# A change to a kernel

A Trainium2 kernel in raw Bass. Each change is traced through the code before it is run; then its result is given, and at the end why.

## The inputs

From the reference program:

~~~python
D_MODEL = 1024
BATCH = 1
SEQ = 1024
DEPTH = 1
N_MIXERS = 2
N_ATTN_LAYERS = (DEPTH + N_MIXERS - 1) // N_MIXERS
N_SSM_LAYERS = DEPTH // N_MIXERS
ATTN_HEAD_DIM = 64
ATTN_HEADS = D_MODEL // ATTN_HEAD_DIM
Q_BLOCK = 128
SSM_EXPAND = 2
SSM_D_INNER = SSM_EXPAND * D_MODEL
SSM_HEAD_DIM = 64
SSM_HEADS = SSM_D_INNER // SSM_HEAD_DIM
SSM_GROUPS = 8
SSM_STATE = 128
SSM_CONV = 4
SSM_CHUNK = 128
SSM_XBC = SSM_D_INNER + 2 * SSM_GROUPS * SSM_STATE
FFN_DIM = 2816
FFN_CONV = 3
PLE_DIM = 256
LN_EPS = 1e-5
RMS_EPS = 1e-5
DEEPNORM_ALPHA = (2 * DEPTH) ** 0.25
DEEPNORM_BETA = (8 * DEPTH) ** -0.25
RET_HEADS = 4
RET_HEAD_DIM = D_MODEL // 2 // RET_HEADS
RET_WIDTH = RET_HEADS * RET_HEAD_DIM
RET_CHUNK = 128
DN_HEADS = 4
DN_HEAD_DIM = D_MODEL // 2 // DN_HEADS
DN_WIDTH = DN_HEADS * DN_HEAD_DIM
DN_CHUNK = 64
CONV_WIDTH = 4
ROPE_THETA = 10000.0
N_GROUPS = 4
EXPERTS_PER_GROUP = 8
N_EXPERTS = N_GROUPS * EXPERTS_PER_GROUP
TOP_K = 2
D_EXPERT = D_MODEL // 2
N_MOD = 6
def setup_inputs(seed=0):
    out = dict(first_inputs(seed))
    for name, value in second_inputs(seed + 1).items():
        if name != "x":
            out[name + "_2"] = value
    return out
def setup_inputs(seed=0):
    import zlib
    import numpy as np
    out = dict(_drawn_inputs(seed))
    spreads = {}
    factors = {'ffn_conv_b': 3.982,
     'ple_b_gate': 8.0,
     'norm1_w_2': 3.395,
     'dn_norm_w_2': 6.807,
     'norm2_w_2': 2.821,
     'b_group_2': 8.701,
     'b_expert_2': 8.0,
     'final_norm_w_2': 26.423}
    for name, (base, spread) in spreads.items():
        noise = np.random.default_rng([zlib.crc32(name.encode()), seed]).standard_normal(out[name].shape)
        drawn = base * np.exp(spread * noise) if base else spread * noise
        out[name] = __import__('jax').numpy.asarray(drawn.astype(out[name].dtype))
    for name, factor in factors.items():
        out[name] = (out[name] * factor).astype(out[name].dtype)
    return out
~~~

## The kernel

This version passes the check below. Parts that the changes do not touch are left out, as marked.

~~~python
import itertools
from contextlib import ExitStack
import numpy as np
import concourse.bass as bass
from concourse import mybir
F32 = mybir.dt.float32
F32R = mybir.dt.float32r
BF16 = mybir.dt.bfloat16
I32 = mybir.dt.int32
U32 = mybir.dt.uint32
ALU = mybir.AluOpType
ACT = mybir.ActivationFunctionType
AX_X = mybir.AxisListType.X
ds = bass.ds
P = 128
T = 1024
D = 1024
TT = T // P
DT = D // P
HALF = 512
# ... lines 21 to 30 left out
MH = 4
# ... lines 32 to 48 left out
TWO_PI = 2.0 * np.pi
PI2_A = 6.28125
PI2_B = float(np.float32(np.round((TWO_PI - PI2_A) * 2.0 ** 21) / 2.0 ** 21))
PI2_C = TWO_PI - PI2_A - PI2_B
ROUND = 1.5 * 2.0 ** 23
MASKED = -(2.0 ** 100)
def group(pe, out, operands):
    last = len(operands) - 1
    for n, (stationary, moving) in enumerate(operands):
        ins = pe.matmul(out, stationary, moving, start=(n == 0), stop=(n == last))
    return ins
def split_group(pe, out, operands, start=True, stop=True):
    last = 3 * len(operands) - 1
    n = 0
    for (s_high, s_low), (m_high, m_low) in operands:
        for stationary, moving in ((s_high, m_high), (s_high, m_low), (s_low, m_high)):
            ins = pe.matmul(out, stationary, moving, start=start and n == 0, stop=stop and n == last)
            n += 1
    return ins
THIN = 32
TILES = P // THIN
FCHUNK = T // TILES
# ... lines 71 to 80 left out
SCALE = HD ** -0.5
# ... lines 82 to 84 left out
GROUP_AT = (0,) + tuple(itertools.accumulate(GROUP_SIZE))
# ... lines 86 to 88 left out
def stage_attention(nc, d, m):
    with ExitStack() as ctx:
        def sb(name, shape, dt=F32):
            return ctx.enter_context(nc.sbuf_tensor(name, shape, dt))
        def sem(name):
            return nc.alloc_semaphore(name)
        x_high, x_low = sb("x0T_high", [P, DT, T], F32R), m.x_low
        w_raw = sb("qkv_raw", [P, DT, P])
        w_high, w_low = sb("qkv_high", [P, 3, DT, P], F32R), sb("qkv_low", [P, 3, DT, P], F32R)
# ... lines 98 to 127 left out
        scored, maxed, exped, inverted, normed = (sem(n) for n in (
# ... lines 129 to 132 left out
        ps = m.ps
        block = ctx.enter_context(nc.Block())
# ... lines 135 to 215 left out
        def _(pe):
# ... lines 217 to 222 left out
            def piece(u, n):
                p, g = u // TT, PIECE_GROUP[n]
                part = n - GROUP_AT[g]
# ... lines 226 to 423 left out
        def _(act):
            def qk_copy(p, j, h, bank):
                return act.activation(qk[:, p % 2, j, h * HALF:(h + 1) * HALF], ps[:, bank, :], ACT.Copy,
                                      scale=(SCALE if j == 0 else 1.0))
# ... lines 428 to 443 left out
            def exponent(u, head):
# ... lines 445 to 452 left out
                act.activation(probs[:, u % 2, head, 0:width], scores_at(u, head)[:, 0:width], ACT.Exp,
                               bias=top[:, c:c + 1], accum_out=total[:, c:c + 1]).then_inc(exped, 1)
# ... lines 455 to 506 left out
        ins = pe.transpose(ps[:, bank + k // 4, (k % 4) * P:(k % 4 + 1) * P], rows[:, k * P:(k + 1) * P],
                           ident)
# ... lines 509 to 562 left out
def stage_attention_out(nc, d, m):
    with ExitStack() as ctx:
        def sb(name, shape, dt=F32):
            return ctx.enter_context(nc.sbuf_tensor(name, shape, dt))
        def sem(name):
            return nc.alloc_semaphore(name)
# ... lines 569 to 575 left out
        ps = m.ps
        block = ctx.enter_context(nc.Block())
        @block.sync
        def _(sp):
            for t in range(TT):
                sp.dma_start(m.res[:, t, :], d["x"][:, t, :]).then_inc(row_loaded[t], 16)
                if t == 0:
                    sp.dma_start(norm.g[:], d["ln_mix_g"].partition_broadcast(P)).then_inc(ln_loaded, 16)
                    sp.dma_start(norm.b[:], d["ln_mix_b"].partition_broadcast(P)).then_inc(ln_loaded, 16)
            sp.dma_start(m.w_up[:], d["ffn_w_up"][0]).then_inc(m.up_loaded, 16)
            for t in range(TT):
                sp.wait_ge(norm.shifted, t + 1)
                sp.dma_start(d["x1_rows"][:, t, :], m.res[:, t, :]).then_inc(spilled, 16)
            sp.wait_ge(spilled, 16 * TT)
# ... lines 590 to 606 left out
        def _(dve):
            def low(t):
                c = slice(t * P, (t + 1) * P)
                dve.wait_ge(high_done, t + 1)
                dve.tensor_tensor(m.x_low[:, :, c], two_banks(ps, 4 + 2 * (t % 2)),
                                  m.x_high[:, :, c].bitcast(F32), ALU.subtract).then_inc(low_done, 1)
# ... lines 613 to 627 left out
        def _(act):
            for t in range(TT + 2):
                if t < TT:
                    norm.on_scalar(act, t)
                if t >= 2:
                    act.wait_ge(x_turned, t - 1)
                    act.activation(m.x_high[:, :, (t - 2) * P:(t - 1) * P], two_banks(ps, 4 + 2 * (t % 2)),
                                   ACT.Copy).then_inc(high_done, 1)
        @block.gpsimd
        def _(pool):
            split_up(pool, m, 0)
            pool.wait_ge(ln_loaded, 32)
            for t in range(TT):
                norm.on_pool(pool, m.res[:, t, :], t)
# ... lines 642 to 652 left out
def stage_ffn_up(nc, d, m):
    with ExitStack() as ctx:
        def sb(name, shape, dt=F32):
            return ctx.enter_context(nc.sbuf_tensor(name, shape, dt))
        def sem(name):
            return nc.alloc_semaphore(name)
        TAPS = 3
        w, w_high, w_low = m.w_up, m.w_up_high, m.w_up_low
        taps = sb("ffn_taps", [P, FT, TAPS])
        bias = sb("ffn_bias", [P, FT])
        conv = sb("ffn_conv", [P, 2, T])
        gate = sb("ffn_gate", [P, 2, T])
        taps_loaded = sem("taps_loaded")
        loaded, w_split, multiplied = m.up_loaded, m.w_up_split, m.up_multiplied
        tap2, tap1, tap0, gelued = sem("up_tap2"), sem("up_tap1"), sem("up_tap0"), sem("up_gelued")
        gated = [sem("up_gated0"), sem("up_gated1")]
        ps = m.ps
        block = ctx.enter_context(nc.Block())
# ... lines 671 to 675 left out
        def _(sp):
            sp.dma_start(taps[:], d["ffn_taps"]).then_inc(taps_loaded, 16)
            sp.dma_start(bias[:], d["ffn_bias"]).then_inc(taps_loaded, 16)
            def load(c):
                sp.wait_ge(w_split[1], c)
                sp.dma_start(w[:], d["ffn_w_up"][c]).then_inc(loaded, 16)
            with sp.Fori(0, FT // 2 - 1) as i:
                load(2 * i + 1)
                load(2 * i + 2)
            load(FT - 1)
            for s in range(2):
                sp.dma_start(m.w_down[:, s], d["ffn_w_down"][s]).then_inc(m.down_loaded[s], 16)
        @block.gpsimd
        def _(pool):
            with pool.Fori(0, FT // 2 - 1) as i:
                split_up(pool, m, 2 * i + 1)
                split_up(pool, m, 2 * i + 2)
            split_up(pool, m, FT - 1)
# ... lines 694 to 707 left out
        def _(act):
            act.wait_ge(taps_loaded, 32)
            with act.Fori(0, FT // 2) as i:
                for s in range(2):
# ... lines 712 to 714 left out
                    act.activation(conv[:, s, :], g_of(s), ACT.Identity, bias=bias[:, ds(c, 1)],
                                   scale=taps[:, ds(c, 1), TAPS - 1]).then_inc(tap2, 1)
# ... lines 717 to 735 left out
class PerLayerInput:
    STEPS = DT * N_MOD
# ... lines 738 to 743 left out
        self.d, self.m, self.ps = d, m, m.ps
        self.w, self.wp, self.pT, self.bg, self.z, self.c, self.wa, self.nw, self.square = m.ple_tiles
        self.loaded = [sem(f"ple_loaded{n}") for n in range(NH)]
        self.p_loaded, self.rows_loaded, self.c_loaded = sem("ple_p_loaded"), sem("ple_rows_loaded"), sem("c_loaded")
        self.a_loaded = [sem(f"ada_loaded{n}") for n in range(N_MOD)]
        self.ada = [sem(f"ada_step{n}") for n in range(N_MOD)]
        self.summed, self.biased, self.gated, self.scaled, self.added = (
            sem("ple_" + n) for n in ("summed", "biased", "gated", "scaled", "added"))
# ... lines 752 to 778 left out
    def on_tensor(self, pe, turn, turned_out):
# ... lines 780 to 785 left out
        for t in range(TT):
            rows = slice(t * P, (t + 1) * P)
# ... lines 788 to 844 left out
    def on_vector(self, dve):
# ... lines 846 to 857 left out
        def norm_scale(j):
            scale = self.m.mod[:, (3 * j + 1) * D:(3 * j + 2) * D]
# ... lines 860 to 882 left out
def stage_ffn_down_and_input(nc, d, m):
    with ExitStack() as ctx:
        def sb(name, shape, dt=F32):
            return ctx.enter_context(nc.sbuf_tensor(name, shape, dt))
        def sem(name):
            return nc.alloc_semaphore(name)
# ... lines 889 to 891 left out
        w_high, w_low = sb("w_down_high", [P, 2, D], F32R), sb("w_down_low", [P, 2, D], F32R)
        h_high, h_low = sb("h_high", [P, 2, HALF], F32R), sb("h_low", [P, 2, HALF], F32R)
        norm = Norm(sb, sem, "ln2")
        loaded = m.down_loaded
        w_high_done, w_split, h_high_done, h_split, multiplied = (two("down_" + n) for n in (
            "w_high_done", "w_split", "h_high_done", "h_split", "multiplied"))
        g_loaded, summed, added = sem("ln2_loaded"), sem("down_summed"), sem("down_added")
        x_turned, x_turned_out = sem("x2_turned"), sem("x2_turned_out")
        x1_loaded = sem("down_x1_loaded")
        ps = m.ps
# ... lines 902 to 904 left out
        block = ctx.enter_context(nc.Block())
        def feature_read(eng, k):
            eng.wait_ge(h_split[k % 2], PAIRS + k // 2 + 1)
        def over_features(eng, body, between=None):
# ... lines 909 to 956 left out
        def _(act):
            def high(half, s, k, before, first, last):
                if not (isinstance(before, int) and before == 0):
                    act.wait_ge(multiplied[s], before)
                act.activation(h_high[:, s], m.hT[:, at(k), half * HALF:(half + 1) * HALF]
                               .rearrange("p a t -> p (a t)"), ACT.Copy).then_inc(h_high_done[s], 1)
                act.wait_ge(loaded[s], 16 * before + 16)
                act.activation(w_high[:, s], w[:, s], ACT.Copy).then_inc(w_high_done[s], 1)
            act.dma_start(m.res[:], d["x1_rows"]).then_inc(x1_loaded, 16)
            def turn_out(t):
                act.wait_ge(x_turned, t + 1)
                act.activation(m.xT[:, :, t * P:(t + 1) * P], two_banks(ps, 2 * min(t, BACK - 1)),
                               ACT.Copy).then_inc(x_turned_out, 1)
# ... lines 970 to 984 left out
        def _(pool):
            def low(half, s, k, before, first, last):
                pool.wait_ge(w_high_done[s], before + 1)
                pool.tensor_tensor(w_low[:, s], w[:, s], w_high[:, s].bitcast(F32), ALU.subtract
                                   ).then_inc(w_split[s], 1)
            for _ in over_features(pool, low):
                pass
            feature_read(pool, 12)
            feature_read(pool, 11)
            ple.on_pool(pool)
        @block.tensor
        def _(pe):
            def multiply(half, s, k, before, first, last):
                pe.wait_ge(h_split[s], before + 1)
                pe.wait_ge(w_split[s], before + 1)
                for t in range(BACK):
                    for n in range(NH):
                        if first and half:
                            pe.wait_ge(added, NH * t + n + 1)
                        c, cols = slice(t * P, (t + 1) * P), slice(n * HALF, (n + 1) * HALF)
                        ins = split_group(pe, ps[:, NH * t + n, :],
                                          [((h_high[:, s, c], h_low[:, s, c]),
                                            (w_high[:, s, cols], w_low[:, s, cols]))], first, last)
                        if last and not (t == BACK - 1 and n == NH - 1):
                            ins.then_inc(summed, 1)
                ins.then_inc(multiplied[s], 1)
            def turn(t):
# ... lines 1012 to 1016 left out
                turn_tile(pe, ps, 2 * min(t, BACK - 1), m.res[:, t, :], m.ident[:]).then_inc(x_turned, 1)
# ... lines 1018 to 1021 left out
        def _(dve):
            def low(half, s, k, before, first, last):
                dve.wait_ge(h_high_done[s], before + 1)
                dve.tensor_tensor(h_low[:, s], m.hT[:, at(k), half * HALF:(half + 1) * HALF]
                                  .rearrange("p a t -> p (a t)"), h_high[:, s].bitcast(F32), ALU.subtract
                                  ).then_inc(h_split[s], 1)
            def add_back(half, t):
                for n in range(NH):
                    row = m.res[:, half * BACK + t, n * HALF:(n + 1) * HALF]
                    if t == BACK - 1 and n == NH - 1:
                        dve.wait_ge(multiplied[1], (half + 1) * FT // 2)
                    else:
                        dve.wait_ge(summed, half * (NH * BACK - 1) + NH * t + n + 1)
# ... lines 1035 to 1044 left out
            for half in over_features(dve, low, norm_between):
# ... lines 1046 to 1059 left out
def stage_modulated_norm(nc, d, m, name, second):
    with ExitStack() as ctx:
        def sb(name, shape, dt=F32):
            return ctx.enter_context(nc.sbuf_tensor(name, shape, dt))
        def sem(name):
            return nc.alloc_semaphore(name)
# ... lines 1066 to 1069 left out
            sem(name + "_" + n) for n in ("meaned", "rooted", "inverted", "scaled", "shifted"))
# ... lines 1071 to 1074 left out
        shift, scale = m.mod[:, j * D:(j + 1) * D], m.mod[:, (j + 1) * D:(j + 2) * D]
        block = ctx.enter_context(nc.Block())
        @block.scalar
        def _(act):
            act.wait_ge(meaned, 1)
            act.activation(ss[:], ss[:], ACT.Sqrt).then_inc(rooted, 1)
            for t in range(TT):
                act.wait_ge(turned, t + 1)
                act.activation(m.xT[:, :, t * P:(t + 1) * P], two_banks(m.ps, 2 * (t % 2)), ACT.Copy
                               ).then_inc(turned_out, 1)
        @block.vector
        def _(dve):
# ... lines 1087 to 1090 left out
            for t in range(TT):
# ... lines 1092 to 1096 left out
                dve.scalar_tensor_tensor(h[:, s], m.res[:, t, :], inv[:, t:t + 1], scale, ALU.mult, ALU.mult
# ... lines 1098 to 1101 left out
        def _(pe):
            for t in range(TT):
                pe.wait_ge(shifted, t + 1)
                if t >= 2:
                    pe.wait_ge(turned_out, t - 1)
                turn_tile(pe, m.ps, 2 * (t % 2), h[:, t % 2], m.ident[:]).then_inc(turned, 1)
        @block.sync
        def _(sp):
            if second:
                C = GROUPS + EXPERTS
                sp.dma_start(m.w_route[:], d["w_route"]).then_inc(m.route_loaded, 16)
                sp.dma_start(m.route_bias[:, 0:GROUPS], d["b_group"].partition_broadcast(P)
                             ).then_inc(m.route_loaded, 16)
                sp.dma_start(m.route_bias[:, GROUPS:C], d["b_expert"].partition_broadcast(P)
                             ).then_inc(m.route_loaded, 16)
                sp.dma_start(m.token_ids[:], d["token_ids"]).then_inc(m.route_loaded, 16)
                sp.dma_start(m.iota[:], d["iota"].partition_broadcast(P)).then_inc(m.route_loaded, 16)
                for t in range(TT):
                    sp.wait_ge(shifted, t + 1)
                    sp.dma_start(d["h2_rows"][t * P:(t + 1) * P, :], h[:, t % 2]).then_inc(stored[t % 2], 16)
                for s in range(2):
                    sp.wait_ge(stored[s], 16 * (TT // 2))
            else:
                for n in range(2):
                    sp.dma_start(m.w_rows[:, n], d["w_rows"][n]).then_inc(m.rows_loaded, 16)
                sp.dma_start(m.w_ab[:], d["w_ab"]).then_inc(m.rows_loaded, 16)
                sp.dma_start(d["mod_row"], m.mod[0:1, :]).then_inc(spilled, 16)
                for t in range(TT):
# ... lines 1130 to 1136 stand in the diff
            return ctx.enter_context(nc.sbuf_tensor(name, shape, dt))
        def sem(name):
            return nc.alloc_semaphore(name)
        F = MHD // 2
        w, wab = m.w_rows, m.w_ab
        ab_cols = sb("ab_cols", [P, FCHUNK])
        pos = sb("pos", [P, TT], I32)
        posf = sb("posf", [P, TT])
        freq = sb("freq", [P, F])
        angle = sb("angle", [P, TT, F])
        turns = sb("turns", [P, 2, TT, F])
        rows = sb("dn_rows", [P, 2, MH])
        ab = sb("ab", [P, TT, 2 * MH])
# ... lines 1150 to 1156 stand in the diff
            "loaded", "step", "exped", "summed", "sums_read"))
        reloaded = sem("rows_reloaded")
# ... lines 1159 to 1290 stand in the diff
NORMED = 2 * MH
def stage_retention_and_cols(nc, d, m):
    with ExitStack() as ctx:
        def sb(name, shape, dt=F32):
            return ctx.enter_context(nc.sbuf_tensor(name, shape, dt))
        def sem(name):
            return nc.alloc_semaphore(name)
        F = MHD // 2
        ROOT_AT = 6
        tables, kdecay = m.ret_tables, m.ret_kdecay
        decay, qdecay, sdecay = tables[:, 0], tables[:, 1], tables[:, 2]
        product = sb("rot_product", [P, 2, 2, MW])
        rot = sb("rot", [P, 2, MW])
        kw = sb("ret_kw", [P, MW])
        qT = sb("ret_qT", [P, MW])
        kT = sb("ret_kT", [P, MW])
        qwT = sb("ret_qwT", [P, MW])
        sT = sb("ret_sT", [P, MW])
        state = sb("ret_state", [P, MW])
        w, taps, pick, root_scale = m.w_cols, m.dn_taps, m.l2_pick, m.l2_scale
        conv = sb("dn_conv", [P, 2, T])
        square = sb("l2_square", [P, T])
        root = sb("l2_root", [2 * THIN, HALF])
        spread = sb("l2_spread", [P, 2, T])
        loaded, cols_loaded, taps_loaded, l2_loaded = m.ret_loaded, m.cols_loaded, m.taps_loaded, m.l2_loaded
# ... lines 1316 to 1318 left out
        kw_done, scored, decayed, grown, summed, o_out, shrunk, state_done = (
            sem("ret_" + n) for n in ("kw_done", "scored", "decayed", "grown", "summed", "o_out", "shrunk",
# ... lines 1321 to 1327 left out
        ps = m.ps
        rq, rk, rv = m.r_rows
        block = ctx.enter_context(nc.Block())
        def sums(c):
            return ps[:, 4 + 2 * (c % 2):6 + 2 * (c % 2), :].rearrange("p b n -> p (b n)")
        def rotate(eng, j, x, n):
            x = x[:, n, :].rearrange("p (h c f) -> p h c f", c=2, f=F)
            xc = product[:, j, 0].rearrange("p (h c f) -> p h c f", c=2, f=F)
            xs = product[:, j, 1].rearrange("p (h c f) -> p h c f", c=2, f=F)
            out = rot[:, j].rearrange("p (h c f) -> p h c f", c=2, f=F)
            if n:
                eng.wait_ge(rotated[j], 2 * n)
            for tab, to in ((m.cos, xc), (m.sin, xs)):
                row = tab[:, n:n + 1, :].unsqueeze(1).to_broadcast([P, MH, 2, F])
                eng.tensor_tensor(to, x, row, ALU.mult).then_inc(product_done[j], 1)
            eng.wait_ge(product_done[j], 2 * n + 2)
            if n:
                eng.wait_ge(turned, n)
            eng.tensor_tensor(out[:, :, 0, :], xc[:, :, 0, :], xs[:, :, 1, :], ALU.subtract
                              ).then_inc(rotated[j], 1)
            eng.tensor_tensor(out[:, :, 1, :], xs[:, :, 0, :], xc[:, :, 1, :], ALU.add
                              ).then_inc(rotated[j], 1)
        @block.sync
        def _(sp):
            for c in range(2, QKV):
                sp.wait_ge(cols_summed, c - 1)
                sp.dma_start(w[:, c % 2], d["w_cols"][c]).then_inc(cols_loaded[c % 2], 16)
            sp.wait_ge(inverted, 2)
            for h in range(2):
                sp.dma_start(d["l2_rows"][:, h * HALF:(h + 1) * HALF],
                             root[h * THIN:h * THIN + NORMED, :]).then_inc(stored, 16)
# ... lines 1359 to 1365 left out
        def _(pool):
            def keys(n):
# ... lines 1368 to 1371 left out
                pool.tensor_tensor(heads_of(kw[:]), heads_of(rot[:, 1]),
                                   kdecay[:].unsqueeze(2).to_broadcast([P, MH, MHD]), ALU.mult
                                   ).then_inc(kw_done, 1)
            pool.wait_ge(loaded, 32)
# ... lines 1376 to 1382 left out
        def _(dve):
            def taps_of(c):
                for back in range(1, TAPS):
# ... lines 1386 to 1389 left out
                    dve.scalar_tensor_tensor(conv[:, c % 2, back:T], sums(c)[:, 0:T - back],
                                             taps[:, c, TAPS - 1 - back:TAPS - back],
                                             conv[:, c % 2, back:T], ALU.mult, ALU.add).then_inc(tapped, 1)
            def weigh(n):
                dve.wait_ge(q_out, n + 1)
                if n:
                    dve.wait_ge(summed, n)
# ... lines 1397 to 1399 left out
            def grow(n):
                dve.wait_ge(summed, n + 1)
# ... lines 1402 to 1406 left out
            dve.wait_ge(loaded, 32)
            dve.wait_ge(taps_loaded, 16)
            rotate(dve, 0, rq, 0)
            for n in range(TT):
                if n == ROOT_AT:
                    dve.wait_ge(picked, 2 * NORMED)
                    dve.wait_ge(l2_loaded, 32)
                    dve.tensor_scalar(root[:], ps[0:2 * THIN, 3, :], EPS, None, ALU.add).then_inc(rooting, 1)
# ... lines 1415 to 1429 left out
        def _(act):
            def first_tap(c):
# ... lines 1432 to 1434 left out
                act.activation(conv[:, c % 2, :], sums(c), ACT.Identity, scale=taps[:, c, TAPS - 1:TAPS]
# ... lines 1436 to 1450 left out
            act.wait_ge(taps_loaded, 16)
# ... lines 1452 to 1535 left out
def stage_delta(nc, d, m):
    with ExitStack() as ctx:
        def sb(name, shape, dt=F32):
            return ctx.enter_context(nc.sbuf_tensor(name, shape, dt))
        def sem(name):
            return nc.alloc_semaphore(name)
# ... lines 1542 to 1554 left out
        loaded, shrunk, state_done = sem("dn_loaded"), sem("dn_shrunk"), sem("dn_state_done")
# ... lines 1556 to 1574 left out
        ps = m.ps
# ... lines 1576 to 1578 left out
        PIECES_PER_PAIR = 2 * GATE_CHUNKS * TT // CHUNK_PAIRS
        block = ctx.enter_context(nc.Block())
# ... lines 1581 to 1742 left out
        def _(act):
# ... lines 1744 to 1766 left out
            def scale_retention(row):
                act.wait_ge(r_inverted, 1)
                for h in range(MH):
                    ins = act.activation(m.r_norm[:, row, head(h)], m.r_norm[:, row, head(h)], ACT.Copy,
                                         scale=r_inv[:, row, h:h + 1])
# ... lines 1772 to 1821 left out
        def _(pe):
            def gate_piece(i, n):
                g, part = n // 2 + PIECES_PER_PAIR // 2 * i, n % 2
# ... lines 1825 to 1939 left out
def stage_mix_out(nc, d, m):
    with ExitStack() as ctx:
        def sb(name, shape, dt=F32):
            return ctx.enter_context(nc.sbuf_tensor(name, shape, dt))
        def sem(name):
            return nc.alloc_semaphore(name)
# ... lines 1946 to 1950 left out
        part = sb("mix_part", [P, 2, HALF])
        square = sb("norm2_square", [P, D])
        res_squared = sem("norm2_squared")
        turned, turned_out, summed, gated, added = (sem("mix_" + n) for n in (
# ... lines 1955 to 1958 left out
        ps = m.ps
        block = ctx.enter_context(nc.Block())
        @block.sync
        def _(sp):
            sp.dma_start(gate1, d["mod_row"][0, 2 * D:3 * D].partition_broadcast(P)).then_inc(gate_loaded, 16)
            for t in range(TT):
                sp.dma_start(m.res[:, t, :], d["res_rows"][:, t, :]).then_inc(res_loaded[t], 16)
            for j in (0, 1, 3, 4, 5):
                sp.dma_start(m.mod[:, j * D:(j + 1) * D],
                             d["mod_row"][0, j * D:(j + 1) * D].partition_broadcast(P)).then_inc(mod_loaded, 16)
            sp.wait_ge(mod_loaded, 80)
# ... lines 1970 to 2045 left out
def stage_route(nc, d, m):
    with ExitStack() as ctx:
        def sb(name, shape, dt=F32):
            return ctx.enter_context(nc.sbuf_tensor(name, shape, dt))
        def sem(name):
            return nc.alloc_semaphore(name)
        C = GROUPS + EXPERTS
        FAR = 64.0
        w, bias, ids, iota = m.w_route, m.route_bias, m.token_ids, m.iota
# ... lines 2055 to 2081 left out
        loaded = m.route_loaded
        summed, exped, ranked, rows_marked, blocks_marked, tabled = (sem("route_" + n) for n in (
            "summed", "exped", "ranked", "rows_marked", "blocks_marked", "tabled"))
        step = sem("route_step")
        both_ready, shifted = sem("route_both_ready"), sem("route_shifted")
        cols_summed, cols_out = sem("route_cols_summed"), sem("route_cols_out")
        ps = m.ps
        block = ctx.enter_context(nc.Block())
        SCAN = 5
        @block.sync
        def _(sp):
            for n in range(UPS):
                sp.dma_start(m.raw_up[:, n].rearrange("p (k n) -> p k n", k=2),
                             d["w13"][0, :, n // HT, 2 * (n % HT):2 * (n % HT) + 2]).then_inc(m.up_loaded[n], 16)
            for k in range(HT):
                sp.dma_start(m.raw_down[:, k], d["w2"][0, :, k]).then_inc(m.down_loaded[k], 16)
        @block.tensor
        def _(pe):
# ... lines 2100 to 2106 left out
            flat = both[:].rearrange("p t e -> p (t e)")
# ... lines 2108 to 2117 left out
        def _(act):
            act.wait_ge(cols_summed, 1)
            act.activation(log_cols[:], ps[:, 0, :], ACT.Copy).then_inc(cols_out, 1)
            act.wait_ge(shifted, 1)
            act.activation(g_exp[:], g_exp[:], ACT.Exp).then_inc(exped, 1)
            act.wait_ge(shifted, 2)
            act.activation(second[:], second[:], ACT.Exp).then_inc(exped, 1)
# ... lines 2125 to 2228 left out
def stage_experts(nc, d, m):
    with ExitStack() as ctx:
        def sb(name, shape, dt=F32):
            return ctx.enter_context(nc.sbuf_tensor(name, shape, dt))
        def sem(name):
            return nc.alloc_semaphore(name)
        def two(name):
            return [sem(name + "0"), sem(name + "1")]
        RING = 6
        gate2 = m.mod[:, 5 * D:6 * D]
        raw_up, raw_down = m.raw_up, m.raw_down
        w_high = sb("moe_w_high", [P, RING, D], F32R)
        w_low = sb("moe_w_low", [P, RING, D], F32R)
        x_high = sb("moe_x_high", [P, DT, P], F32R)
        x_low = sb("moe_x_low", [P, DT, P], F32R)
# ... lines 2244 to 2259 left out
        ps = m.ps
        block = ctx.enter_context(nc.Block())
# ... lines 2262 to 2480 left out
        def sb(name, shape, dt=F32):
            return ctx.enter_context(nc.sbuf_tensor(name, shape, dt))
        def sem(name):
            return nc.alloc_semaphore(name)
# ... lines 2485 to 2492 left out
        loaded, first, gated, added, squared, meaned, rooted, inverted, normed, stored = (
            sem("fin_" + n) for n in ("loaded", "first", "gated", "added", "squared", "meaned",
                                      "rooted", "inverted", "normed", "stored"))
        block = ctx.enter_context(nc.Block())
        @block.gpsimd
        def _(pool):
            for t in range(TT):
                s = t % DEEP
                if t >= DEEP:
                    pool.wait_ge(added, t - DEEP + 1)
                for j in range(TOP):
                    pool.indirect_dma_start(y[j][s][:], None, d["y_rows"],
                                            bass.IndirectOffsetOnAxis(ap=m.slot[:, j, t:t + 1], axis=0)
                                            ).then_inc(gathered[s], 16)
# ... lines 2507 to 2546 left out
        def _(sp):
            sp.dma_start(w[:], d["final_norm_w"].partition_broadcast(P)).then_inc(loaded, 16)
            for t in range(TT):
                sp.wait_ge(normed, t + 1)
                sp.dma_start(out[:, t, :], m.res[:, t, :]).then_inc(stored, 16)
            sp.wait_ge(stored, 16 * TT)
# ... lines 2553 to 2558 left out
    scale = MHD ** -0.5
# ... lines 2560 to 2575 left out
    return np.concatenate([np.asarray(blocks[n], np.float32) for n in CONSTS], 1)
# ... lines 2577 to 2579 left out
        m.ps = ctx.enter_context(nc.psum_tensor("ps", [P, 8, HALF], F32))
        m.consts = ctx.enter_context(nc.sbuf_tensor("consts", [P, P * len(CONSTS)], F32))
        m.consts_loaded = ctx.enter_context(nc.semaphore("consts_loaded"))
        m.ident, m.ones, m.upto, m.before, m.ahead = (
            m.consts[:, n * P:(n + 1) * P] for n in range(len(CONSTS)))
        def sb(stack, name, shape, dt=F32, side=None):
            return stack.enter_context(nc.sbuf_tensor(name, shape, dt, side=side))
# ... lines 2587 to 2604 left out
        m.x_high = sb(right, "x1T_high", [P, DT, T], F32R, "right")
        m.x_low = sb(right, "x1T_low", [P, DT, T], F32R, "right")
# ... lines 2607 to 2624 left out
        m.xT = sb(ctx, "xT", [P, DT, T], F32, "right")
# ... lines 2626 to 2629 left out
    m.cos = sb(stack, "cos", [P, TT, MHD // 2])
    m.sin = sb(stack, "sin", [P, TT, MHD // 2])
    m.dn_g, m.dn_cum, m.dn_last, m.dn_tail, m.dn_bexp, m.dn_beta = (
        sb(stack, "dn_" + name, [P, TT, MH]) for name in ("g", "cum", "last", "tail", "bexp", "beta"))
# ... lines 2634 to 2650 left out
        flat = m.res[:].rearrange("p t n -> p (t n)")
        m.r_rows = [rq, flat[:, 0:TT * MW].rearrange("p (t n) -> p t n", n=MW),
                    flat[:, TT * MW:].rearrange("p (t n) -> p t n", n=MW)]
        with ExitStack() as s2:
            sb(s2, "mod_first_kept", [P, N_MOD * D + TT])
            m.rows_loaded = s2.enter_context(nc.semaphore("rows_loaded"))
            m.w_rows = sb(s2, "w_rows", [P, 2, DT, HALF])
            m.w_ab = sb(s2, "w_ab", [P, DT, THIN])
            m.w_cols = sb(ahead, "w_cols", [P, 2, DT, P], F32, "right")
            m.ret_tables = sb(ahead, "ret_tables", [P, 3, MW], F32, "right")
            m.ret_kdecay = sb(ahead, "ret_kdecay", [P, MH], F32, "right")
            m.dn_taps = sb(ahead, "dn_taps", [P, QKV, TAPS], F32, "right")
            m.l2_pick = sb(ahead, "l2_pick", [P, NORMED, THIN], F32, "right")
            m.l2_scale = sb(ahead, "l2_scale", [2 * THIN, 1], F32, "right")
            m.cols_loaded = [ahead.enter_context(nc.semaphore(f"cols_loaded{c}")) for c in range(2)]
            m.ret_loaded, m.taps_loaded, m.l2_loaded = (
                ahead.enter_context(nc.semaphore(n)) for n in ("ret_loaded", "rc_taps_loaded", "l2_loaded"))
# ... lines 2668 to 2715 left out
    scale = np.where(np.arange(THIN) < MH, MHD ** -0.5, 1.0).astype(np.float32)
# ... lines 2717 to 2735 left out
    l2_pick, l2_scale = l2_tables()
# ... lines 2737 to 2796 left out
~~~

## The check

Each version is built for the chip and then run in the instruction-level simulator with its race detector on. The run must end, and the outputs must be finite and agree with the reference within bounds. A version can fail by a data race, a semaphore race, a deadlock, NaN or inf, wrong values, a read of memory that it has not written, or a refusal by the build. The simulator fills memory that was never written with NaN and refuses most reads of bytes that still belong to an earlier tile.

## Change 1, to the kernel above

~~~diff
--- before.py
+++ after.py
@@ -1130,7 +1130,6 @@
                     sp.dma_start(d["res_rows"][:, t, :], m.res[:, t, :]).then_inc(spilled, 16)
                 sp.wait_ge(spilled, 16 * (TT + 1))
 ROW_CHUNKS = 3
-ROW_BANKS = 6
 def stage_project_rows(nc, d, m):
     with ExitStack() as ctx:
         def sb(name, shape, dt=F32):
@@ -1150,7 +1149,11 @@
         z = sb("dn_z", [P, TT, MH])
         zmin = sb("dn_zmin", [P, TT, MH])
         soft = sb("dn_soft", [P, TT, MH])
-        summed, out = sem("rows_summed"), sem("rows_out")
+        x_high, x_low = sb("rows_x_high", [P, 2, T], F32R), sb("rows_x_low", [P, 2, T], F32R)
+        w_high, w_low = sb("rows_w_high", [P, 2, HALF], F32R), sb("rows_w_low", [P, 2, HALF], F32R)
+        x_high_done, x_split, w_high_done, w_split, multiplied, summed = (sem("rows_" + n) for n in (
+            "x_high_done", "x_split", "w_high_done", "w_split", "multiplied", "summed"))
+        out = [sem("rows_out_act"), sem("rows_out_dve")]
         ab_summed, ab_out, ab_turned, ab_done = (sem("ab_" + n) for n in ("summed", "out", "turned", "done"))
         pos_loaded, step, folded = sem("pos_loaded"), sem("angle_step"), sem("angle_folded")
         loaded, gate_step, exped, cum_summed, sums_read = (sem("dg_" + n) for n in (
@@ -1159,132 +1162,195 @@
         ps = m.ps
         shape = [P, TT, MH]
         N = TT * MH
+        STEPS = ROW_CHUNKS * DT
         block = ctx.enter_context(nc.Block())
         def flat(t):
             return t[:].rearrange("p t h -> p (t h)")
+        def evict_ready(eng, c, t):
+            if t == TT - 1:
+                eng.wait_ge(multiplied, DT * (c + 1))
+            else:
+                eng.wait_ge(summed, (TT - 1) * c + t + 1)
         @block.sync
         def _(sp):
             sp.dma_start(rows[:, 0, :], d["dt_bias"].partition_broadcast(P)).then_inc(loaded, 16)
             sp.dma_start(rows[:, 1, :], d["a_log"].partition_broadcast(P)).then_inc(loaded, 16)
             sp.dma_start(pos[:], d["positions"]).then_inc(pos_loaded, 16)
             sp.dma_start(freq[:], d["freq"].partition_broadcast(P)).then_inc(pos_loaded, 16)
-            for c in range(2):
-                sp.dma_start(m.w_cols[:, c], d["w_cols"][c]).then_inc(m.cols_loaded[c], 16)
-            sp.dma_start(m.ret_tables[:], d["ret_tables"]).then_inc(m.ret_loaded, 16)
-            sp.dma_start(m.ret_kdecay[:], d["ret_kdecay"]).then_inc(m.ret_loaded, 16)
-            sp.dma_start(m.dn_taps[:], d["dn_taps"]).then_inc(m.taps_loaded, 16)
-            sp.dma_start(m.l2_pick[:], d["l2_pick"]).then_inc(m.l2_loaded, 16)
-            sp.dma_start(m.l2_scale[:], d["l2_scale"]).then_inc(m.l2_loaded, 16)
-            sp.wait_ge(summed, TT)
+            sp.wait_ge(w_split, DT)
             sp.dma_start(w[:, 0], d["w_rows"][2]).then_inc(reloaded, 16)
+        @block.gpsimd
+        def _(pool):
+            for s in range(STEPS):
+                c, k = s // DT, s % DT
+                pool.wait_ge(w_high_done, s + 1)
+                pool.tensor_tensor(w_low[:, s % 2], w[:, c % 2, k, :], w_high[:, s % 2].bitcast(F32), ALU.subtract
+                                   ).then_inc(w_split, 1)
         @block.tensor
         def _(pe):
-            def row_tile(i):
-                n, t = i // TT, i % TT
-                if i >= ROW_BANKS:
-                    pe.wait_ge(out, i - ROW_BANKS + 1)
-                group(pe, ps[:, i % ROW_BANKS, :], [(m.xT[:, k, t * P:(t + 1) * P], w[:, n % 2, k, :])
-                                                    for k in range(DT)]).then_inc(summed, 1)
+            def tile(s, t):
+                c, k = s // DT, s % DT
+                if c and k == 0:
+                    pe.wait_ge(out[t % 2], TT // 2 * (c - 1) + t // 2 + 1)
+                part = slice(t * P, (t + 1) * P)
+                ins = split_group(pe, ps[:, t, :], [((x_high[:, s % 2, part], x_low[:, s % 2, part]),
+                                                     (w_high[:, s % 2], w_low[:, s % 2]))], k == 0, k == DT - 1)
+                if k == DT - 1 and t < TT - 1:
+                    ins.then_inc(summed, 1)
+                return ins
             pe.wait_ge(m.rows_loaded, 48)
             thin_group(pe, ps[:, 6, 0:FCHUNK], wab, m.xT, TILES).then_inc(ab_summed, 1)
-            row_tile(0)
-            pe.wait_ge(ab_out, 1)
-            for h in range(2):
-                ins = pe.transpose(ps[:, 7, h * P:(h + 1) * P], ab_cols[:, h * P:(h + 1) * P], m.ident[:])
-            ins.then_inc(ab_turned, 1)
-            for i in range(1, 6):
-                row_tile(i)
-            pe.wait_ge(gate_step, 5)
-            pe.matmul(ps[:, 6, 0:N], m.upto[:], flat(m.dn_g), start=True, stop=True)
-            pe.matmul(ps[:, 6, N:2 * N], m.ones[:], flat(m.dn_g), start=True, stop=True).then_inc(cum_summed, 1)
-            for i in range(6, 2 * TT):
-                row_tile(i)
-            pe.wait_ge(reloaded, 16)
-            for i in range(2 * TT, 3 * TT):
-                row_tile(i)
+            for s in range(STEPS):
+                pe.wait_ge(x_split, s + 1)
+                pe.wait_ge(w_split, s + 1)
+                if s == 0:
+                    for t in range(3):
+                        tile(s, t)
+                    pe.wait_ge(ab_out, 1)
+                    for h in range(2):
+                        ins = pe.transpose(ps[:, 7, h * P:(h + 1) * P], ab_cols[:, h * P:(h + 1) * P], m.ident[:])
+                    ins.then_inc(ab_turned, 1)
+                    for t in range(3, TT - 1):
+                        tile(s, t)
+                    pe.wait_ge(ab_done, 2)
+                    tile(s, TT - 1).then_inc(multiplied, 1)
+                elif s == DT:
+                    for t in range(TT - 2):
+                        tile(s, t)
+                    pe.wait_ge(out[0], TT // 2)
+                    pe.wait_ge(gate_step, 5)
+                    pe.matmul(ps[:, 6, 0:N], m.upto[:], flat(m.dn_g), start=True, stop=True)
+                    pe.matmul(ps[:, 6, N:2 * N], m.ones[:], flat(m.dn_g), start=True, stop=True
+                              ).then_inc(cum_summed, 1)
+                    tile(s, TT - 1)
+                    pe.wait_ge(sums_read, 2)
+                    tile(s, TT - 2).then_inc(multiplied, 1)
+                else:
+                    for t in range(TT):
+                        ins = tile(s, t)
+                    ins.then_inc(multiplied, 1)
         @block.scalar
         def _(act):
-            def row_copy(i):
-                act.wait_ge(summed, i + 1)
-                act.activation(m.r_rows[i // TT][:, i % TT, :], ps[:, i % ROW_BANKS, :], ACT.Copy
-                               ).then_inc(out, 1)
-            act.wait_ge(ab_summed, 1)
-            act.activation(ab_cols[:], ps[:, 6, 0:FCHUNK], ACT.Copy).then_inc(ab_out, 1)
-            row_copy(0)
-            act.wait_ge(ab_turned, 1)
-            for h in range(2):
-                act.activation(ab[:, h::2, :],
-                               ps[:, 7, h * P:(h + 1) * P].rearrange("p (j c) -> p j c", c=THIN)[:, :, 0:2 * MH],
-                               ACT.Copy).then_inc(ab_done, 1)
-            act.wait_ge(gate_step, 3)
-            act.activation(soft[:], soft[:], ACT.Exp, scale=-1.0).then_inc(exped, 1)
-            act.activation(rows[:, 1, :], rows[:, 1, :], ACT.Exp).then_inc(exped, 1)
-            act.wait_ge(exped, 1)
-            act.activation(soft[:], soft[:], ACT.Ln, bias=1.0).then_inc(exped, 1)
-            for i in range(1, 6):
-                row_copy(i)
-            act.wait_ge(sums_read, 3)
-            act.activation(m.dn_bexp[:], m.dn_cum[:], ACT.Exp).then_inc(exped, 1)
-            act.activation(m.dn_tail[:], m.dn_tail[:], ACT.Exp).then_inc(exped, 1)
-            act.activation(m.dn_last[:], m.dn_last[:], ACT.Exp).then_inc(exped, 1)
-            act.wait_ge(ab_done, 2)
-            act.activation(m.dn_beta[:], ab[:, :, MH:2 * MH], ACT.Sigmoid).then_inc(exped, 1)
-            for i in range(6, TT):
-                row_copy(i)
-            act.wait_ge(folded, 1)
-            act.activation(m.sin[:], m.sin[:], ACT.Sin)
-            act.wait_ge(folded, 2)
-            act.activation(m.cos[:], m.cos[:], ACT.Sin)
-            for i in range(TT, ROW_CHUNKS * TT):
-                row_copy(i)
+            def high(s):
+                c, k = s // DT, s % DT
+                if s >= 2:
+                    act.wait_ge(multiplied, s - 1)
+                act.activation(x_high[:, s % 2], m.xT[:, k, :], ACT.Copy).then_inc(x_high_done, 1)
+                if s == 0:
+                    act.wait_ge(m.rows_loaded, 48)
+                if s == 2 * DT:
+                    act.wait_ge(reloaded, 16)
+                act.activation(w_high[:, s % 2], w[:, c % 2, k, :], ACT.Copy).then_inc(w_high_done, 1)
+            def evict(c):
+                for t in range(0, TT, 2):
+                    evict_ready(act, c, t)
+                    act.activation(m.r_rows[c][:, t, :], ps[:, t, :], ACT.Copy).then_inc(out[0], 1)
+            for s in range(STEPS):
+                high(s)
+                if s == 1:
+                    act.wait_ge(ab_summed, 1)
+                    act.activation(ab_cols[:], ps[:, 6, 0:FCHUNK], ACT.Copy).then_inc(ab_out, 1)
+                    act.wait_ge(ab_turned, 1)
+                    for h in range(2):
+                        act.activation(ab[:, h::2, :], ps[:, 7, h * P:(h + 1) * P]
+                                       .rearrange("p (j c) -> p j c", c=THIN)[:, :, 0:2 * MH],
+                                       ACT.Copy).then_inc(ab_done, 1)
+                if s == 3:
+                    act.wait_ge(gate_step, 3)
+                    act.activation(soft[:], soft[:], ACT.Exp, scale=-1.0).then_inc(exped, 1)
+                    act.activation(rows[:, 1, :], rows[:, 1, :], ACT.Exp).then_inc(exped, 1)
+                if s == 4:
+                    act.wait_ge(exped, 1)
+                    act.activation(soft[:], soft[:], ACT.Ln, bias=1.0).then_inc(exped, 1)
+                if s == 5:
+                    act.wait_ge(ab_done, 2)
+                    act.activation(m.dn_beta[:], ab[:, :, MH:2 * MH], ACT.Sigmoid).then_inc(exped, 1)
+                if s == DT + 2:
+                    act.wait_ge(sums_read, 3)
+                    act.activation(m.dn_bexp[:], m.dn_cum[:], ACT.Exp).then_inc(exped, 1)
+                    act.activation(m.dn_tail[:], m.dn_tail[:], ACT.Exp).then_inc(exped, 1)
+                    act.activation(m.dn_last[:], m.dn_last[:], ACT.Exp).then_inc(exped, 1)
+                if s == 2 * DT + 3:
+                    act.wait_ge(folded, 1)
+                    act.activation(m.sin[:], m.sin[:], ACT.Sin)
+                    act.wait_ge(folded, 2)
+                    act.activation(m.cos[:], m.cos[:], ACT.Sin)
+                if s == DT or s == 2 * DT:
+                    evict(s // DT - 1)
+            evict(ROW_CHUNKS - 1)
         @block.vector
         def _(dve):
-            dve.wait_ge(pos_loaded, 32)
-            dve.tensor_copy(posf[:], pos[:]).then_inc(step, 1)
-            dve.wait_ge(step, 1)
-            dve.tensor_tensor(angle[:], posf[:].unsqueeze(2).to_broadcast([P, TT, F]),
-                              freq[:].unsqueeze(1).to_broadcast([P, TT, F]), ALU.mult).then_inc(step, 1)
-            dve.wait_ge(loaded, 32)
-            dve.wait_ge(ab_done, 2)
-            dve.tensor_tensor(z[:], ab[:, :, 0:MH], rows[:, 0, :].unsqueeze(1).to_broadcast(shape), ALU.add
-                              ).then_inc(gate_step, 1)
-            dve.wait_ge(gate_step, 1)
-            dve.tensor_scalar(zmin[:], z[:], 0.0, None, ALU.min).then_inc(gate_step, 1)
-            dve.wait_ge(gate_step, 2)
-            dve.scalar_tensor_tensor(soft[:], z[:], 0.0, zmin[:], ALU.max, ALU.subtract).then_inc(gate_step, 1)
-            dve.wait_ge(exped, 3)
-            dve.scalar_tensor_tensor(soft[:], z[:], 0.0, soft[:], ALU.max, ALU.add).then_inc(gate_step, 1)
-            dve.wait_ge(gate_step, 4)
-            dve.scalar_tensor_tensor(m.dn_g[:], soft[:], -1.0, rows[:, 1, :].unsqueeze(1).to_broadcast(shape),
-                                     ALU.mult, ALU.mult).then_inc(gate_step, 1)
-            dve.wait_ge(cum_summed, 1)
-            dve.tensor_copy(flat(m.dn_cum), ps[:, 6, 0:N]).then_inc(sums_read, 1)
-            dve.tensor_copy(flat(m.dn_last), ps[:, 6, N:2 * N]).then_inc(sums_read, 1)
-            dve.wait_ge(sums_read, 2)
-            dve.tensor_tensor(m.dn_tail[:], m.dn_last[:], m.dn_cum[:], ALU.subtract).then_inc(sums_read, 1)
-            dve.wait_ge(exped, 7)
-            dve.tensor_tensor(m.dn_bexp[:], m.dn_bexp[:], m.dn_beta[:], ALU.mult)
-            n = 2
-            for j, (tab, lead) in enumerate(((m.sin, 0.0), (m.cos, 0.25))):
-                k = turns[:, j]
-                dve.wait_ge(step, n)
-                dve.tensor_scalar(k, angle[:], 1.0 / TWO_PI, lead, ALU.mult, ALU.add).then_inc(step, 1)
-                dve.wait_ge(step, n + 1)
-                dve.tensor_scalar(k, k, ROUND, ROUND, ALU.add, ALU.subtract).then_inc(step, 1)
-                n += 2
-                before = angle
-                for part in (PI2_A, PI2_B, PI2_C):
+            def low(s):
+                dve.wait_ge(x_high_done, s + 1)
+                dve.tensor_tensor(x_low[:, s % 2], m.xT[:, s % DT, :], x_high[:, s % 2].bitcast(F32), ALU.subtract
+                                  ).then_inc(x_split, 1)
+            def evict(c):
+                for t in range(1, TT, 2):
+                    evict_ready(dve, c, t)
+                    dve.tensor_copy(m.r_rows[c][:, t, :], ps[:, t, :]).then_inc(out[1], 1)
+            def angle_piece(j, piece):
+                tab, lead = ((m.sin, 0.0), (m.cos, 0.25))[j]
+                k, n = turns[:, j], 2 + 6 * j
+                if piece == 0:
                     dve.wait_ge(step, n)
-                    dve.scalar_tensor_tensor(tab[:], k, -part, before[:], ALU.mult, ALU.add).then_inc(step, 1)
-                    before = tab
-                    n += 1
-                dve.wait_ge(step, n)
-                dve.tensor_scalar(tab[:], tab[:], lead * TWO_PI, float(np.float32(3.1415925)), ALU.add, ALU.min
-                                  ).then_inc(step, 1)
-                n += 1
-                dve.wait_ge(step, n)
-                dve.tensor_scalar(tab[:], tab[:], -float(np.float32(3.1415925)), None, ALU.max
-                                  ).then_inc(folded, 1)
+                    dve.tensor_scalar(k, angle[:], 1.0 / TWO_PI, lead, ALU.mult, ALU.add).then_inc(step, 1)
+                    dve.wait_ge(step, n + 1)
+                    dve.tensor_scalar(k, k, ROUND, ROUND, ALU.add, ALU.subtract).then_inc(step, 1)
+                if piece == 1:
+                    before = angle
+                    for q, part in enumerate((PI2_A, PI2_B, PI2_C)):
+                        dve.wait_ge(step, n + 2 + q)
+                        dve.scalar_tensor_tensor(tab[:], k, -part, before[:], ALU.mult, ALU.add).then_inc(step, 1)
+                        before = tab
+                if piece == 2:
+                    dve.wait_ge(step, n + 5)
+                    dve.tensor_scalar(tab[:], tab[:], lead * TWO_PI, float(np.float32(3.1415925)), ALU.add, ALU.min
+                                      ).then_inc(step, 1)
+                    dve.wait_ge(step, n + 6)
+                    dve.tensor_scalar(tab[:], tab[:], -float(np.float32(3.1415925)), None, ALU.max
+                                      ).then_inc(folded, 1)
+            for s in range(STEPS):
+                low(s)
+                if s == 1:
+                    dve.wait_ge(pos_loaded, 32)
+                    dve.tensor_copy(posf[:], pos[:]).then_inc(step, 1)
+                    dve.wait_ge(step, 1)
+                    dve.tensor_tensor(angle[:], posf[:].unsqueeze(2).to_broadcast([P, TT, F]),
+                                      freq[:].unsqueeze(1).to_broadcast([P, TT, F]), ALU.mult).then_inc(step, 1)
+                if s == 2:
+                    dve.wait_ge(loaded, 32)
+                    dve.wait_ge(ab_done, 2)
+                    dve.tensor_tensor(z[:], ab[:, :, 0:MH], rows[:, 0, :].unsqueeze(1).to_broadcast(shape), ALU.add
+                                      ).then_inc(gate_step, 1)
+                    dve.wait_ge(gate_step, 1)
+                    dve.tensor_scalar(zmin[:], z[:], 0.0, None, ALU.min).then_inc(gate_step, 1)
+                    dve.wait_ge(gate_step, 2)
+                    dve.scalar_tensor_tensor(soft[:], z[:], 0.0, zmin[:], ALU.max, ALU.subtract
+                                             ).then_inc(gate_step, 1)
+                if s == 5:
+                    dve.wait_ge(exped, 3)
+                    dve.scalar_tensor_tensor(soft[:], z[:], 0.0, soft[:], ALU.max, ALU.add).then_inc(gate_step, 1)
+                    dve.wait_ge(gate_step, 4)
+                    dve.scalar_tensor_tensor(m.dn_g[:], soft[:], -1.0, rows[:, 1, :].unsqueeze(1).to_broadcast(shape),
+                                             ALU.mult, ALU.mult).then_inc(gate_step, 1)
+                if s == DT or s == 2 * DT:
+                    evict(s // DT - 1)
+                if s == DT + 1:
+                    dve.wait_ge(cum_summed, 1)
+                    dve.tensor_copy(flat(m.dn_cum), ps[:, 6, 0:N]).then_inc(sums_read, 1)
+                    dve.tensor_copy(flat(m.dn_last), ps[:, 6, N:2 * N]).then_inc(sums_read, 1)
+                    dve.wait_ge(sums_read, 2)
+                    dve.tensor_tensor(m.dn_tail[:], m.dn_last[:], m.dn_cum[:], ALU.subtract).then_inc(sums_read, 1)
+                if s == DT + 4:
+                    dve.wait_ge(exped, 7)
+                    dve.tensor_tensor(m.dn_bexp[:], m.dn_bexp[:], m.dn_beta[:], ALU.mult)
+                if DT + 5 <= s < DT + 8:
+                    angle_piece(0, s - DT - 5)
+                if 2 * DT + 1 <= s < 2 * DT + 3:
+                    angle_piece(1, s - 2 * DT - 1)
+                if s == 2 * DT + 3:
+                    angle_piece(1, 2)
+            evict(ROW_CHUNKS - 1)
 def heads_of(ap):
     return ap.rearrange("p (h n) -> p h n", n=MHD)
 TAPS = 4
~~~

### Trace

1. Hunks in order.
 - `ROW_BANKS` is removed.
 - New SBUF tiles `rows_x_high`, `rows_x_low`, `rows_w_high`, `rows_w_low`. New semaphores `x_high_done`, `x_split`, `w_high_done`, `w_split`, `multiplied`. `out` becomes a pair.
 - `STEPS` and `evict_ready` are added.
 - Sync: the loads of `w_cols` 0 and 1, `ret_tables`, `ret_kdecay`, `dn_taps`, `l2_pick` and `l2_scale` are gone. The reload of `w[:, 0]` now waits on `w_split`.
 - A gpsimd block now makes `w_low`.
 - Tensor: k-outer accumulation in all eight banks, with the gate matmuls placed in bank 6 and the transposes in bank 7.
 - Scalar and vector: high and low splits, evictions of even and odd banks, and the gate and angle work spread over steps.

2. Operands. Each half of `rows_x_*` is 1024 × 4 bytes. The x pair takes 16 KiB and the w pair 8 KiB, so growth is 24 KiB per partition. Allocations of the surrounding scopes are left out in part, so no total can be formed. Pool reads `w` and `w_high`, both SBUF, and never PSUM. Each matmul output of `tile` is `ps[:, t, :]`, 512 fp32, one bank. The vector subtractions take SBUF inputs that both start at partition 0, so the quadrant hazard does not arise.

3. Do the split buffers get overwritten early? At s=2, `high` waits `multiplied` ≥ 1, which `tile(0, 7)` of s=0 gives, so slot 0 is free. At s=10 the wait is 9, given by `tile(s, TT - 2)` of s=8, issued last there. At s=23 it is 22. `x_low` and `w_low` are written after `x_high_done` or `w_high_done` ≥ s+1, which act raises only after that wait. The low passes' reads of the old `x_high` finished before `multiplied`, since PE waited for `x_split` and `w_split`. The rings hold.

4. Start-up, s=0. PE waits `rows_loaded` ≥ 48, writes bank 6 columns 0:256, then tiles 0 to 2. It waits `ab_out` ≥ 1, which act raises at s=1 after `high(1)`; `high(1)` has no `multiplied` wait. PE transposes into bank 7, then runs tiles 3 to 6. Bank 6 is free because of `ab_out`. `tile(0, 7)` follows `ab_done` ≥ 2, so act's reads of bank 7 are over. Vector at s=2 needs `x_high_done` 3, which needs `multiplied` 1, which needs `ab_done` 2, raised by act at s=1. No cycle.

5. Gate chain. Vector at s=2 brings `gate_step` to 3. Act at s=3 waits for 3 and raises `exped` to 2; at s=4 it reaches 3, at s=5 it reaches 4. Vector at s=5 waits `exped` 3 and ends with `gate_step` 5. PE needs 5 only at s=8. Act at s=10 waits `sums_read` 3 and reaches `exped` 7; vector asks for 7 at s=12. These close.

6. Turn of the chunk, s=8. `evict(0)` waits `summed` 1 to 7 for t=0..6 and `multiplied` 8 for t=7. PE increments `summed` seven times per chunk, so (TT-1)*c+t+1 matches for c=1 (8 to 14) and c=2 (15 to 21). `tile(8, t)` waits `out[t % 2]` ≥ t//2+1, so each bank is read before its restart. Before the gate matmuls in bank 6, PE waits `out[0]` ≥ 4, which is the copy of t=6. `tile(8, 7)` touches only bank 7, after `out[1]` ≥ 4. `tile(8, 6)` follows `sums_read` ≥ 2, so vector has left bank 6. Its first matmul carries start and clears the bank's bits. Could vector be stuck at s=9 behind `low(9)`? That needs `high(9)`, which waits `multiplied` 8, already reached. No loop here, and no engine pair shares a bank at one time.

7. Second turn, s=16. `reloaded` ≥ 16 needs the DMA after `w_split` ≥ 8. Pool step 7 is the last reader of `w[:, 0]` and follows act's copy of it. PE waits `out` 4+t//2+1, raised by `evict(1)`. The final `evict(2)` waits `multiplied` 24. Good counts.

8. Angles. `step` is 2 after s=1. With j=0, n=2, waits run 2, 3, then 4, 5, 6, then 7, 8, and `step` ends at 8. With j=1, n=8, waits run 8 up to 14. Steps 13 to 15, 17, 18 and 19 run them in order. Act waits `folded` 2 at s=19, after `high(19)`, so `low(19)` is not held up.

9. The removed loads: who waits for them? `stage_retention_and_cols` binds `loaded, cols_loaded, taps_loaded, l2_loaded = m.ret_loaded, m.cols_loaded, m.taps_loaded, m.l2_loaded`. Its printed waits are pool `pool.wait_ge(loaded, 32)`, vector `dve.wait_ge(loaded, 32)` and `dve.wait_ge(taps_loaded, 16)`, act `act.wait_ge(taps_loaded, 16)`, and later vector `l2_loaded` 32. The two DMAs that raised `ret_loaded` to 32 were `ret_tables` and `ret_kdecay`. `taps_loaded` reached 16 through `dn_taps` alone. All were in the deleted lines, and the new sync block issues only `dt_bias`, `a_log`, `positions`, `freq` and the reload.

10. Does the retention stage issue them itself? Its sync block opens with `for c in range(2, QKV)` and first waits `cols_summed` ≥ 1, then loads `w_cols[2]`. Chunks 0 and 1 are taken as already loaded, and nothing else printed loads them. Lines 1359 to 1365 after it, and other gaps, are left out. Sync lines after that loop would come too late in any case, as the loop itself needs the sum of chunk 0. Had unseen lines issued these DMAs before, the semaphores would have been raised twice in the version that passed.

11. Following it: `ret_loaded` stays 0. Pool sits at its wait for 32, vector at the same wait before `rotate(dve, 0, rq, 0)`, act at `taps_loaded` 16, and sync at `cols_summed`. Because the waits precede the uses, the unwritten `ret_tables` is not read first by those engines.

12. Weighing. The rewritten stage closes on banks, rings and counts; its riskiest access, `tile(8, 6)` in bank 6, is closed by `pe.wait_ge(sums_read, 2)`. SBUF room for 24 KiB remains unsummable and is a small risk of refusal. The missing producers of `ret_loaded` and `taps_loaded` stop the next stage on every schedule. The forecast is a hang in `stage_retention_and_cols`.

Verdict before the run: it deadlocks (chance of passing: 4 in 100).

### Result

The version deadlocked.

~~~text
DeadlockException: Deadlock detected!
simulate(): machine quiescent with 44 timeline(s) still parked — deadlock:
  core 0 I-10053: parked on SemWait { wait: SyncWait { sync_type: semaphore, id: 133, ant_name: Some("rc_cols_summed"), wait_mode: sem_ge_imm, wait_value: Some(1), wait_reg: None }, receive_overhead_ns: 0 }
  core 0 I-10093: parked on SemWait { wait: SyncWait { sync_type: semaphore, id: 114, ant_name: Some("ret_loaded"), wait_mode: sem_ge_imm, wait_value: Some(32), wait_reg: None }, receive_overhead_ns: 35 }
  core 0 I-10190: parked on SemWait { wait: SyncWait { sync_type: semaphore, id: 114, ant_name: Some("ret_loaded"), wait_mode: sem_ge_imm, wait_value: Some(32), wait_reg: None }, receive_overhead_ns: 11 }
  core 0 I-10406: parked on SemWait { wait: SyncWait { sync_type: semaphore, id: 115, ant_name: Some("rc_taps_loaded"), wait_mode: sem_ge_imm, wait_value: Some(16), wait_reg: None }, receive_overhead_ns: 4 }
[cut]
~~~

## Trying a fix

Steps 9 to 11 found this fault. The message parks two waits on `ret_loaded` ≥ 32, one on `rc_taps_loaded` ≥ 16 and one on `rc_cols_summed` ≥ 1; the rest is cut. All seven deleted loads must return before sync's `w_split` wait, including the `w_cols` and `l2_loaded` ones.

~~~diff
--- before.py
+++ after.py
@@ -1178,4 +1178,11 @@
             sp.dma_start(pos[:], d["positions"]).then_inc(pos_loaded, 16)
             sp.dma_start(freq[:], d["freq"].partition_broadcast(P)).then_inc(pos_loaded, 16)
+            for c in range(2):
+                sp.dma_start(m.w_cols[:, c], d["w_cols"][c]).then_inc(m.cols_loaded[c], 16)
+            sp.dma_start(m.ret_tables[:], d["ret_tables"]).then_inc(m.ret_loaded, 16)
+            sp.dma_start(m.ret_kdecay[:], d["ret_kdecay"]).then_inc(m.ret_loaded, 16)
+            sp.dma_start(m.dn_taps[:], d["dn_taps"]).then_inc(m.taps_loaded, 16)
+            sp.dma_start(m.l2_pick[:], d["l2_pick"]).then_inc(m.l2_loaded, 16)
+            sp.dma_start(m.l2_scale[:], d["l2_scale"]).then_inc(m.l2_loaded, 16)
             sp.wait_ge(w_split, DT)
             sp.dma_start(w[:, 0], d["w_rows"][2]).then_inc(reloaded, 16)
~~~

The seven DMAs raise `ret_loaded` and `l2_loaded` to 32, `taps_loaded` and both `cols_loaded` to 16, as in the passing version. Their destinations are separate tiles on the right side, already allocated in the version that built, so no space is added. The rewritten row stage ran through to the next stage, and its counts close. What remains is a later fault or a value error that the hang hid, which is a small risk. Chance of passing: 92 in 100.

The patched version passed the check.

The run confirms that the seven restored loads end the hang and that room and values hold; it was not run on a chip. The patch cures the fault and keeps the split, k-outer rewrite. One word is too strong: the loads "must return before sync's `w_split` wait". By the printed code they could also follow the reload of `w[:, 0]`, since sync has no wait there that depends on them. No run tested the seven loads one by one.

## Why change 1 failed

The rule, from the code and the message: a `wait_ge` for a value above 0 is met only by increments that have been made or can still be made. Before the change, the waits in the next stage were met by the same seven loads in this sync block, placed before its wait on `summed`. They supply the data as well as the increments, so deleting the later waits would have left unwritten tiles to be read.

On a chip the failing version would be harmed too: by the code nothing raises these semaphores, and the Trainium skill's page "Debugging Trainium Hangs" lists unsatisfiable semaphore waits as a cause of hangs.

The trace in hindsight. Step 9 decided it, by matching the deleted increments to the waits of the next stage; step 11 named the waiters. Recounted: 24 KiB growth, `summed` 7 per chunk and 21 in all, `multiplied` 24, `step` 8 after the sine part. Step 2 left the SBUF total open; the patched version keeps the same new tiles and passed, so room is settled. Step 10 rested partly on left-out sync lines and inferred their content from the earlier pass; the message supports that inference. The bank, ring and angle counts of steps 3 to 8 agree with the simulator pass of the patched version.

To carry over. When a rewrite of a stage removes DMA loads into tiles and semaphores held on a shared object such as `m`, look in the later stages for the waits on those semaphores and find the remaining producer of each.
